# A change to a kernel

A Trainium2 kernel in Tile. Each change is traced through the code before it is run; then its result is given, and at the end why.

## The inputs

From the reference program:

~~~python
D_MODEL = 1024
BATCH = 1
SEQ = 2048
DEPTH = 1
DEC_BATCH = 8
DEC_SEQ = 8
PAST_LEN = 16384
PAGE_SIZE = 128
H_A = 8
DK_A = 128
DV_A = 128
QK_A = H_A * DK_A
D_A = H_A * DV_A
CHUNK = 64
D_B = 1024
CONV_W = 31
PLE_DIM = 256
EPS = 1e-6
SPLIT_SIZES = (QK_A, QK_A, D_A, D_A, D_B, D_B, D_B, D_MODEL, D_MODEL)
N_IN = sum(SPLIT_SIZES)
SPLIT_POINTS = tuple(int(v) for v in np.cumsum(SPLIT_SIZES)[:-1])
kernel_name = "hybrid_hgrn2_conformer_step"
_first_inputs = setup_inputs
_narrow_inputs = setup_inputs
~~~

The reference program's inputs, by name, type and shape:

~~~text
x_prompt: float32 [1, 2048, 1024]
x_sample: float32 [8, 8, 1024]
state_hgrn: float32 [1, 8, 8, 128, 128]
state_conv: float32 [1, 8, 30, 1024]
p_prompt: float32 [1, 1, 2048, 256]
p_sample: float32 [1, 8, 8, 256]
lb_param: float32 [1, 1024]
norm_mix: float32 [1, 1024]
w_in: float32 [1, 1024, 9216]
b_in: float32 [1, 9216]
gnorm_a: float32 [1, 1024]
w_br_a: float32 [1, 1024, 1024]
conv_w: float32 [1, 31, 1024]
conv_b: float32 [1, 1024]
ln_g: float32 [1, 1024]
ln_b: float32 [1, 1024]
w_br_b: float32 [1, 1024, 1024]
w_o: float32 [1, 1024, 1024]
w_ple: float32 [1, 256, 1024]
w_ple_gate: float32 [1, 1024, 1024]
norm_ple: float32 [1, 1024]
norm_final: float32 [1024]
~~~

## The kernel

This version passes the check below. Parts that the changes do not touch are left out, as marked.

~~~python
import bisect
from contextlib import ExitStack
import concourse.bass as bass
import concourse.tile as tile
from concourse import mybir
from concourse._compat import with_exitstack
from concourse.masks import make_identity
F32 = mybir.dt.float32
F32R = mybir.dt.float32r
I32 = mybir.dt.int32
AF = mybir.ActivationFunctionType
ALU = mybir.AluOpType
PSUM = bass.MemoryType.PSUM
DRAM = bass.MemoryType.DRAM
P = 128
KB = 8
D = 1024
NH = 8
SEQ = 2048
NS = 64
T = SEQ + NS
HALF = 1024
G = 512
CW = 31
EPS = 1e-6
TAP_RATIO = 1.6
RAW_LAG = 1
KTS = 7.7
SIN = 1.0
LVT = ((2.0, (1, 2)), (4.25, (4, 8, 16)), (5.4, (32, 64)))
XS = 48
VEC_AT = 6
FILL_PRIO = 0
LNT = (-0.4, 2, 2.6, 4, 5, 8, 8.1, 9.6, 9.1, 10.5)
# ... lines 35 to 37 left out
LAST_W = 0.3
# ... lines 39 to 42 left out
XON = 4.0
EDGE_W = -0.6
EDGE0 = -2.5
EDGE1 = 3.0
START = [(0, 0, "norm", 2), (0, 0, "norm", 3), (0, 3, "turn", 2), (0, 4, "norm", 4), (0, 5, "turn", 3), (0, 7, "norm", 5),
         (1, 3, "turn", 4), (1, 3, "norm", 6), (2, 0, "turn", 5), (2, 1, "norm", 7), (2, 5, "turn", 6), (3, 1, "turn", 7)]
NV = 4
PAIR = 8
WGN = 8
WG0 = 0.4
WG1 = 0.32
WGL = 1.6
MORE = 2
SUMB = 4
SQB = 4
DGB = 1
WO0 = 0.8
WO1 = 0.7
WOL = 3.4
VEC_U = 0
MASK_U = 2
XOUT0 = 24
XOUT_STEP = 10
XIN0 = 7
XIN1 = 12
GATE_BUFS = 4
UNIT_OF = {"q": 0, "f": 1, "v": 2, "za": 3, "ga": 4, "gb": 5, "zb": 6, "ma": 7, "mb": 8}
def view(t, off, dims):
    return bass.AP(t.tensor, t.offset + off, [list(t.ap[0])] + [list(d) for d in dims])
def f32(ap):
    return ap.bitcast(F32)
@with_exitstack
def tile_hybrid_step(
# ... lines 76 to 81 left out
):
# ... lines 83 to 87 left out
    dram = ctx.enter_context(tc.tile_pool(name="dram", bufs=1, space=DRAM))
    g_dr = dram.tile([D, T], F32, name="g_dr")
    cv_dr = dram.tile([D, T], F32, name="cv_dr")
    zb_dr = dram.tile([D, T], F32, name="zb_dr")
    ma_dr = dram.tile([D, T], F32, name="ma_dr")
    am_dr = dram.tile([D, 2, T], F32, name="am_dr")
    xt_dr = dram.tile([D, HALF + NS], F32, name="xt_dr")
    mg_dr = dram.tile([D, T], F32, name="mg_dr")
    const = ctx.enter_context(tc.tile_pool(name="const", bufs=1))
    xres = ctx.enter_context(tc.tile_pool(name="xres", bufs=1))
    st12 = ExitStack()
    wp = st12.enter_context(tc.tile_pool(name="wp", bufs=3, side="right"))
    stg = st12.enter_context(tc.tile_pool(name="stg", bufs=5, side="right"))
    ps_mm = st12.enter_context(tc.tile_pool(name="ps_mm", bufs=3, space=PSUM))
    st1 = ExitStack()
    c1 = st1.enter_context(tc.tile_pool(name="c1", bufs=1))
    h2 = st1.enter_context(tc.tile_pool(name="h2", bufs=2))
    h1 = st1.enter_context(tc.tile_pool(name="h1", bufs=1))
    xp = st1.enter_context(tc.tile_pool(name="xp", bufs=3))
    sm = st1.enter_context(tc.tile_pool(name="sm", bufs=4))
    ps_1 = st1.enter_context(tc.tile_pool(name="ps_1", bufs=1, space=PSUM))
    nmix = c1.tile([P, D], F32, name="nmix")
    ident = const.tile([P, P], F32, name="ident")
    make_identity(nc, ident)
    mhalf = const.tile([P, 1], F32, name="mhalf")
    nc.vector.memset(mhalf, -0.5)
    lead = const.tile([P, 16], F32, name="lead")
    nc.vector.memset(lead, 0.0)
    X = {}
    def x_alloc(slot, cap=None, second=False):
        cap = cap or (512, 576)[slot]
        if slot == 0:
            X[slot] = tuple(xres.tile([P, KB, cap], F32R, tag=f"x0{e}", name=f"x0{e}") for e in "hl")
        else:
            X[slot] = tuple(
                view(xres.tile([P, KB * 576 + 64], F32R, tag=f"x1{e}", name=f"x1{e}"),
                     XS * second, [[cap, KB], [1, cap]]) for e in "hl")
    xt = {}
    def x_load(b):
        n = P if b < 16 else NS
        t = xp.tile([P, D], F32, tag="xt", name="xt", bufs=4)
        xt[b] = t
        src = x_prompt[0, b * P:(b + 1) * P, :] if b < 16 else x_s2
        nc.sync.dma_start(out=t[0:n], in_=src)
    def x_norm(b):
        n = P if b < 16 else NS
        t = xt[b]
        ss = sm.tile([P, 2], F32, tag="xss", name="xss")
        for e in range(2):
            junk = h1.tile([P, G], F32, tag="kt", name="junk")
            nc.scalar.activation(out=junk[0:n], in_=t[0:n, e * G:(e + 1) * G], func=AF.Square, accum_out=ss[0:n, e:e + 1])
        rs = sm.tile([P, 1], F32, tag="xrs", name="xrs")
# ... lines 140 to 145 left out
    def x_turn(b, e, tags):
        xh, xl = X[b // 4 % 2]
        pt = ps_1.tile([P, 4, P], F32, tag=tags[turns[0] % len(tags)], name="xtr")
        turns[0] += 1
        for i in range(4):
            k = 4 * e + i
            nc.tensor.transpose(pt[:, i, :], xt[b][:, P * k:P * (k + 1)], ident)
        c = slice(P * (b % 4), P * (b % 4 + 1))
        h, l = xh[:, 4 * e:4 * e + 4, c], xl[:, 4 * e:4 * e + 4, c]
        nc.scalar.activation(out=h, in_=pt, func=AF.Copy)
        nc.vector.tensor_tensor(out=l, in0=pt, in1=f32(h), op=ALU.subtract)
    xo = {}
    def x_turn_out(b, e):
        n = P if b < 16 else NS
        if e == 0:
            xo[b] = xp.tile([P, KB, P], F32, tag="xt", name="xo", bufs=4)
        pt = ps_mm.tile([P, 4, P], F32, tag="mm", name="xtr")
        for i in range(4):
            k = 4 * e + i
            nc.tensor.transpose(pt[:, i, 0:n], xt[b][0:n, P * k:P * (k + 1)], ident[0:n, 0:n])
        nc.scalar.activation(out=xo[b][:, 4 * e:4 * e + 4, 0:n], in_=pt[:, :, 0:n], func=AF.Copy)
        if e:
            t0 = P * b - HALF
            nc.scalar.dma_start(out=xt_dr[:, t0:t0 + n].rearrange("(k p) t -> p k t", p=P), in_=xo[b][:, :, 0:n])
    def x_in(slot, e):
        if e == 0:
            x_alloc(slot, second=True)
        t0, n = ((0, 512), (512, 576))[slot]
        nc.sync.dma_start(
            out=f32(X[slot][1][:, 4 * e:4 * e + 4, 0:n]),
            in_=xt_dr[G * e:G * (e + 1), t0:t0 + n].rearrange("(k p) t -> p k t", p=P))
    def x_split(slot, k):
        h, l = X[slot][0][:, k, :], X[slot][1][:, k, :]
        nc.scalar.activation(out=h, in_=f32(l), func=AF.Copy)
        nc.vector.tensor_tensor(out=l, in0=f32(l), in1=f32(h), op=ALU.subtract)
# ... lines 181 to 183 left out
    raw0 = wp.tile([P, KB, P], F32, tag="raw", name="raw", bufs=2)
    nc.sync.dma_start(out=raw0, in_=w_in[0][:, D:D + P].rearrange("(k p) c -> p k c", p=P))
    x_load(2)
    x_load(3)
    every = ("tr", "ab", "kv", "o")
    x_alloc(0)
    x_alloc(1)
    vrow = h1.tile([P, P], F32, tag="sg", name="vrow")
    def load_vec(i):
        if i == 0:
            nc.gpsimd.dma_start(out=vrow[0:72], in_=b_in[0].rearrange("(r c) -> r c", c=P))
        elif i == 7:
            nc.gpsimd.dma_start(out=cw_r, in_=conv_w[0])
        else:
            vec = (gnorm_a, conv_b, ln_g, ln_b, norm_ple, lb_param)[i - 1]
            nc.gpsimd.dma_start(out=vrow[64 + 8 * i:72 + 8 * i], in_=vec[0].rearrange("(r c) -> r c", c=P))
    cw_r = view(h2.tile([P, 2, 576], F32, tag="kq", name="cw_r"), 0, [[1, D]])[0:CW]
    for i in range(NV):
        load_vec(i)
    vcol = const.tile([P, P], F32, name="vcol")
    onest = const.tile([P, P], F32, name="onest")
    lbv = c1.tile([P, NH], F32, name="lbv")
    oml = c1.tile([P, NH], F32, name="oml")
    lmx = c1.tile([P, NH], F32, name="lmx")
    cw = c1.tile([P, KB, 32], F32, name="cw")
    dmask = c1.tile([P, 32], F32, name="dmask")
    smask = c1.tile([NS, 8], F32, name="smask")
    lmask = {h: c1.tile([P, 16], I32, name=f"lmask{h}") for h in (1, 2, 4, 8, 16)}
    def bias(kind, j):
        c = UNIT_OF[kind] * 8 + j
        return vcol[:, c:c + 1]
    def vc(i, j):
        c = 72 + 8 * i + j
        return vcol[:, c:c + 1]
    GNA, CB, LNG, LNB, NPLE, LBP = range(6)
    def set_vectors():
        tr = ps_1.tile([P, G], F32, tag="tr", name="tr")
        nc.tensor.transpose(tr[:, 0:120], vrow[0:120], ident[0:120, 0:120])
        for j in range(KB):
            nc.tensor.transpose(tr[:, 128 + 32 * j:128 + 32 * j + CW], cw_r[:, P * j:P * (j + 1)], ident[0:CW, 0:CW])
        nc.vector.tensor_copy(vcol[:, 0:120], tr[:, 0:120])
        nc.vector.tensor_copy(
# ... lines 226 to 235 left out
    def set_masks():
        nc.vector.memset(onest, 1.0 / D)
        nc.vector.tensor_reduce(
            out=dmask, in_=ident.rearrange("p (a t) -> p t a", t=32), axis=mybir.AxisListType.X, op=ALU.add)
        for h, m in lmask.items():
            nb = 16 // h
            red = c1.tile([P, 16], F32, name="red", tag="red", bufs=2)
            nc.vector.tensor_reduce(
                out=red[:, 0:nb], in_=dmask.rearrange("p (b e i) -> p b e i", e=2, i=h)[:, :, 0, :],
                axis=mybir.AxisListType.X, op=ALU.add)
            nc.vector.tensor_copy(
                m.rearrange("p (b i) -> p b i", i=h), red[:, 0:nb].unsqueeze(2).broadcast_to([P, nb, h]))
        nc.vector.tensor_reduce(
            out=smask, in_=ident[0:NS, 0:NS].rearrange("p (b i) -> p b i", i=8), axis=mybir.AxisListType.X, op=ALU.add)
    lvl = [c1.tile([P, 2, 576], F32, name=f"lvl{i}") for i in range(3)]
    at = c1.tile([P, 4, P], F32, name="at")
    at_s = c1.tile([NS, NS], F32, name="at_s")
    qm = c1.tile([P, 8, NS], F32, name="qm")
    s_all = c1.tile([P, NH, P], F32, name="s_all")
    tails = c1.tile([P, NH, 30], F32, name="tails")
    d32p = ps_1.tile([P, 5, 96], F32, name="d32p")
    nc.vector.memset(d32p, 0.0)
    for t in (lvl[0], lvl[1], lvl[2], at, at_s, qm, tails):
# ... lines 259 to 262 left out
        def __init__(self, n, block, xs, c0, evac, extra=0.0):
            self.n, self.block, self.xs, self.c0, self.evac = n, block, xs, c0, evac
            self.pre, self.mid, self.post, self.loads = [], {}, [], None
            self.i = len(units)
            units.append(self)
            clock.append(clock[-1] + n / 512.0 + extra)
    blocks = []
    class Block:
        def __init__(self, src):
            self.src = src
            self.i = len(blocks)
            self.raw = self.hi = self.lo = None
            blocks.append(self)
    def load_raw(b):
        b.raw = wp.tile([P, KB, P], F32, tag="raw", name="raw", bufs=2)
        nc.sync.dma_start(out=b.raw, in_=b.src.rearrange("(k p) c -> p k c", p=P))
    def split_w(b):
        b.hi = wp.tile([P, KB, P], F32R, tag="whi", name="whi")
        b.lo = wp.tile([P, KB, P], F32R, tag="wlo", name="wlo")
        nc.scalar.activation(out=b.hi, in_=b.raw, func=AF.Copy)
        nc.vector.tensor_tensor(out=b.lo, in0=b.raw, in1=f32(b.hi), op=ALU.subtract)
        b.raw = None
# ... lines 285 to 287 left out
    def store(out, in_, lag=0):
        if lag:
            pend.append((now[0] + lag, out, in_))
        else:
            nc.scalar.dma_start(out=out, in_=in_)
    def flush(i):
        keep = [e for e in pend if e[0] > i]
        for e in pend:
            if e[0] <= i:
                nc.scalar.dma_start(out=e[1], in_=e[2])
        pend[:] = keep
    def at_time(t, fn, prio=2):
        todo.append((t, prio, len(todo), fn))
    s_state = {}
    def lvl_row(h):
        i = (h.bit_length() - 1) % 6
        return lvl[i // 2][:, i % 2, :]
    class Hgrn:
        def __init__(self, j, tok0, smp):
            self.j, self.tok0, self.smp = j, tok0, smp
            self.n = 576 if smp else 512
            self.m = 5 if smp else 4
            self.kq = self.rp = self.v = self.za = None
        def alloc_kq(self):
            if self.kq is None:
                self.kq = h2.tile([P, 2, 576], F32, tag="kq", name="kq")
                self.rp = h2.tile([P, 2, 576], F32, tag="rp", name="rp")
                nc.gpsimd.memset(self.rp[:, 0, 0:self.n], 1.0)
        def evac_f(self, ps, o, n):
            self.alloc_kq()
            nc.scalar.activation(out=self.rp[:, 1, o:o + n], in_=ps[:, 0:n], func=AF.Sigmoid, bias=bias("f", self.j))
        def evac_q(self, ps, o, n):
            nc.scalar.activation(out=self.kq[:, 1, o:o + n], in_=ps[:, 0:n], func=AF.Silu, bias=bias("q", self.j))
        def evac_v(self, ps, o, n):
            if o == 0:
                self.vt = h1.tile([P, 576], F32, tag="vt", name="vt")
            nc.scalar.activation(out=self.vt[:, o:o + n], in_=ps[:, 0:n], func=AF.Identity, bias=bias("v", self.j))
        def evac_za(self, ps, o, n):
            if o == 0:
                self.za = h2.tile([P, 576], F32, tag="za", name="za")
            nc.scalar.activation(out=self.za[:, o:o + n], in_=ps[:, 0:n], func=AF.Silu, bias=bias("za", self.j))
        def v_turn(self):
            self.v = h2.tile([P, 4, P], F32, tag="v", name="v")
            pt = ps_1.tile([P, G], F32, tag="tr", name="vtr")
            for c in range(4):
                nc.tensor.transpose(pt[:, P * c:P * (c + 1)], self.vt[:, P * c:P * (c + 1)], ident)
            nc.scalar.activation(out=self.v, in_=pt.rearrange("p (c d) -> p c d", c=4), func=AF.Copy)
        def v_turn_sample(self):
            self.vs = h1.tile([NS, P], F32, tag="vs", name="vs")
            pt = ps_1.tile([P, G], F32, tag="tr", name="vtr")
            nc.tensor.transpose(pt[0:NS, 0:P], self.vt[:, 512:576], ident)
            nc.scalar.activation(out=self.vs, in_=pt[0:NS, 0:P], func=AF.Copy)
            self.s0 = xp.tile([P, 8, P], F32, tag="xt", name="s0", bufs=4)
            nc.sync.dma_start(out=self.s0, in_=state_hgrn[0, :, self.j].rearrange("b k v -> k b v"))
            self.vm = xp.tile([NS, 8, P], F32, tag="xt", name="vm", bufs=4)
            nc.gpsimd.tensor_tensor(
                out=self.vm, in0=self.vs.unsqueeze(1).broadcast_to([NS, 8, P]),
                in1=smask.unsqueeze(2).broadcast_to([NS, 8, P]), op=ALU.mult)
        def prep(self):
            n, j = self.n, self.j
            f = self.rp[:, 1, 0:n]
            nc.vector.tensor_scalar(
                out=f, in0=f, scalar1=oml[:, j:j + 1], scalar2=lbv[:, j:j + 1], op0=ALU.mult, op1=ALU.add)
            nc.scalar.activation(out=self.kq[:, 0, 0:n], in_=f, func=AF.Identity, scale=-1.0, bias=1.0)
            nc.vector.tensor_scalar(out=f, in0=f, scalar1=1e-30, scalar2=None, op0=ALU.max)
        def grow(self, h):
            n = self.n if h <= 4 else 512
            nb = n // (2 * h)
            io = view(self.rp, 0, [[576 + h, 2], [2 * h, nb], [1, h]])
            tt = view(self.rp, 576 + 2 * h - 1, [[-h, 2], [2 * h, nb], [0, h]])
            nc.vector.tensor_tensor(out=io, in0=io, in1=tt, op=ALU.mult)
        def decay(self, h):
            n = self.n if h <= 4 else 512
            nb = n // (2 * h)
            lv = lvl_row(h)
            if h == 1:
                o = view(lv, 1, [[2, n // 2]])
                a, b = (view(t, 577, [[2, n // 2]]) for t in (self.kq, self.rp))
            else:
                o = view(lv, 0, [[h, 2], [2 * h, nb], [1, h]])
                a, b = (view(t, 0, [[576 + h, 2], [2 * h, nb], [1, h]]) for t in (self.kq, self.rp))
            nc.vector.tensor_tensor(out=o, in0=a, in1=b, op=ALU.mult)
        def chunks(self, h):
            for c in range(4):
                yield c, 4
            if self.smp and h <= 4:
                yield 4, 2
        def mm_diag(self):
            for c, nq in self.chunks(0):
                for b in range(nq):
                    o = P * c + 32 * b
                    nc.tensor.matmul(
                        d32p[32 * b:32 * b + 32, c, 0:32], lhsT=self.kq[:, 0, o:o + 32], rhs=self.kq[:, 1, o:o + 32],
                        start=True, stop=True)
        def mm_level(self, h):
            lv = lvl_row(h)
            kk = self.kq[:, 0, :] if h == 1 else lv
            if h == 16:
                self.ab = ps_1.tile([P, 4, P], F32, tag="ab", name="ab")
# ... lines 387 to 402 left out
        def evac_diag(self):
            m = self.m
            self.d32 = h1.tile([P, 5, 32], F32, tag="d32", name="d32")
            nc.vector.tensor_tensor(
                out=self.d32[:, 0:m], in0=d32p[:, 0:m, 0:32], in1=dmask.unsqueeze(1).broadcast_to([P, m, 32]),
                op=ALU.mult)
        def evac_level(self, h):
            m = 4 if h > 4 else self.m
            nb = 16 // h
            src = (view(self.ab, 0, [[P, 4], [16, 1], [1, 16]]) if h == 16 else
                   view(d32p, 16 + 16 * h.bit_length(), [[96, m], [h, nb], [1, h]]))
            nc.vector.copy_predicated(
                view(self.d32, h, [[32, m], [2 * h, nb], [1, h]]),
                view(lmask[h], 0, [[0, m], [h, nb], [1, h]]),
                src)
        def gather(self):
            for b in range(4):
                r = slice(32 * b, 32 * b + 32)
                nc.scalar.activation(out=at[r, :, r], in_=self.d32[r, 0:4, :], func=AF.Copy)
            for b in range(2):
                nc.scalar.activation(
                    out=at[64 * b:64 * b + 32, :, 64 * b + 32:64 * b + 64],
                    in_=self.ab[64 * b:64 * b + 32, :, 64 * b + 32:64 * b + 64], func=AF.Copy)
            nc.scalar.activation(out=at[0:64, :, 64:P], in_=self.ab[0:64, :, 64:P], func=AF.Copy)
            if self.smp:
                for b in range(2):
                    r = slice(32 * b, 32 * b + 32)
                    nc.scalar.activation(out=at_s[r, r], in_=self.d32[r, 4, :], func=AF.Copy)
        def final(self):
            n = self.n
            nc.vector.tensor_tensor(
                out=self.kq[:, :, 0:n], in0=self.kq[:, :, 0:n], in1=self.rp[:, :, 0:n], op=ALU.mult)
            if self.smp:
                nc.vector.tensor_copy(
                    view(qm, 0, [[72, 8], [1, 8]]), self.kq[:, 1, 512:576].rearrange("p (b i) -> p b i", i=8))
        def k_turn(self):
            self.kt = h1.tile([P, 4, P], F32, tag="kt", name="kt")
            pt = ps_1.tile([P, G], F32, tag="tr", name="ktr")
            for c in range(4):
                nc.tensor.transpose(pt[:, P * c:P * (c + 1)], self.kq[:, 0, P * c:P * (c + 1)], ident)
            nc.scalar.activation(out=self.kt, in_=pt.rearrange("p (c d) -> p c d", c=4), func=AF.Copy)
        def k_turn_sample(self):
            self.kts = h1.tile([NS, P], F32, tag="kts", name="kts")
            pt = ps_1.tile([P, G], F32, tag="tr", name="ktr")
            nc.tensor.transpose(pt[0:NS, 0:P], self.kq[:, 0, 512:576], ident)
            nc.scalar.activation(out=self.kts, in_=pt[0:NS, 0:P], func=AF.Copy)
        def mm_kv(self):
            self.kv = ps_1.tile([P, 4, P], F32, tag="kv", name="kv")
            for c in range(4):
                nc.tensor.matmul(self.kv[:, c, :], lhsT=self.kt[:, c, :], rhs=self.v[:, c, :], start=True, stop=True)
        def chain(self):
            j = self.j
            prev = s_state.get(j)
            st = h2.tile([P, 4, P], F32, tag="st", name="st")
            self.s = [prev]
            for c in range(4):
# ... lines 459 to 461 left out
                if prev is None:
                    nc.vector.tensor_copy(out, self.kv[:, c, :])
                else:
                    nc.vector.scalar_tensor_tensor(
                        out=out, in0=prev, scalar=self.rp[:, 1, P * c + P - 1:P * c + P], in1=self.kv[:, c, :],
                        op0=ALU.mult, op1=ALU.add)
                prev = out
# ... lines 469 to 472 left out
        def mm_o(self):
            self.o = ps_1.tile([P, 4, P], F32, tag="o", name="o")
            for c in range(4):
                last = self.s[c] is None
                nc.tensor.matmul(self.o[:, c, :], lhsT=at[:, c, :], rhs=self.v[:, c, :], start=True, stop=last)
                if not last:
                    nc.tensor.matmul(
                        self.o[:, c, :], lhsT=self.kq[:, 1, P * c:P * (c + 1)], rhs=self.s[c], start=False, stop=True)
        def norm(self, o, n, m):
            ss = sm.tile([P, 4], F32, tag="oss", name="oss")
            on = h1.tile([P, 4, P], F32, tag="on", name="on")
            for c in range(m):
                nc.scalar.activation(out=on[0:n, c, :], in_=o[0:n, c, :], func=AF.Square, accum_out=ss[0:n, c:c + 1])
            rs = sm.tile([P, 4], F32, tag="ors", name="ors")
# ... lines 487 to 490 left out
            for c in range(m):
                nc.scalar.activation(out=on[0:n, c, :], in_=o[0:n, c, :], func=AF.Copy, scale=rs[0:n, c:c + 1])
            return on
        def norm_o(self):
            self.on = self.norm(self.o, P, 4)
        def turn_o(self):
            j, t0 = self.j, self.tok0
            pt = ps_1.tile([P, G], F32, tag="tr", name="otr")
            for c in range(4):
                nc.tensor.transpose(pt[:, P * c:P * (c + 1)], self.on[:, c, :], ident)
            g = stg.tile([P, 576], F32, tag="st", name="gst")
            nc.vector.scalar_tensor_tensor(
                out=g[:, 0:G], in0=pt, scalar=vc(GNA, j), in1=self.za[:, 0:G], op0=ALU.mult, op1=ALU.mult)
            store(g_dr[P * j:P * (j + 1), t0:t0 + G], g[:, 0:G], 1)
        def sample_o(self):
            self.os = ps_1.tile([P, 4, P], F32, tag="o", name="os")
            o = self.os[0:NS, 0, :]
            nc.tensor.matmul(o, lhsT=at_s, rhs=self.vs, start=True, stop=False)
            for b in range(8):
                nc.tensor.matmul(o, lhsT=qm[:, b, :], rhs=self.s0[:, b, :], start=False, stop=(b == 7))
        def sample_decay(self):
            dl = self.rp[:, 1, 512:576].rearrange("p (b i) -> p b i", i=8)[:, :, 7:8]
            nc.gpsimd.tensor_tensor(out=self.s0, in0=self.s0, in1=dl.broadcast_to([P, 8, P]), op=ALU.mult)
        def sample_state(self, e):
            kv = ps_1.tile([P, 4, P], F32, tag="kv", name="kvs")
            nc.tensor.matmul(
                kv.rearrange("p b v -> p (b v)"), lhsT=self.kts,
                rhs=self.vm[:, 4 * e:4 * e + 4, :].rearrange("p b v -> p (b v)"), start=True, stop=True)
            s0 = self.s0[:, 4 * e:4 * e + 4, :]
            nc.vector.tensor_tensor(out=s0, in0=s0, in1=kv, op=ALU.add)
            if e:
                store(nh_s[0, :, self.j].rearrange("b k v -> k b v"), self.s0, 1)
        def sample_norm(self):
            self.ons = self.norm(self.os, NS, 1)
        def sample_turn(self):
            j = self.j
            pt = ps_1.tile([P, G], F32, tag="tr", name="otr")
            nc.tensor.transpose(pt[:, 0:NS], self.ons[0:NS, 0, :], ident[0:NS, 0:NS])
            g = stg.tile([P, 576], F32, tag="st", name="gst")
            nc.vector.scalar_tensor_tensor(
                out=g[:, 0:NS], in0=pt[:, 0:NS], scalar=vc(GNA, j), in1=self.za[:, 512:576], op0=ALU.mult, op1=ALU.mult)
            store(g_dr[P * j:P * (j + 1), SEQ:T], g[:, 0:NS], 1)
        def plan(self, t0, tv):
            smp = self.smp
            ev = []
            def put(t, *fns):
                for fn in fns:
                    at_time(t0 + t, fn, 0)
            put(0.0, self.prep)
            for i, h in enumerate((1, 2, 4, 8, 16, 32, 64)):
                put(0.75 * i, lambda h=h: self.decay(h), lambda h=h: self.grow(h))
            for t, hs in LVT:
# ... lines 543 to 566 left out
    class Conv:
        def __init__(self, j, tok0, smp):
            self.j, self.tok0, self.smp = j, tok0, smp
            self.u = None
        def evac_gb(self, ps, n):
            self.sg = h1.tile([P, G], F32, tag="sg", name="sg")
            nc.scalar.activation(out=self.sg[:, 0:n], in_=ps[:, 0:n], func=AF.Sigmoid, bias=bias("gb", self.j))
        def evac_ga(self, ps, o, n):
            j = self.j
            if self.u is None:
                self.u = h2.tile([P, 30 + G], F32, tag="u", name="u")
# ... lines 578 to 580 left out
                if self.smp:
                    self.us = h1.tile([P, 8, 38], F32, tag="us", name="us")
# ... lines 583 to 595 left out
        def taps(self, i0, i1):
            j = self.j
            if i0 == 0:
                self.acc = h2.tile([P, G], F32, tag="acc", name="acc")
# ... lines 600 to 609 left out
        def state_load(self):
            j = self.j
            self.sc = []
            for e in range(2):
                r = stg.tile([P, 576], F32, tag="st", name="scr")[0:120, 0:P]
                nc.sync.dma_start(
                    out=r, in_=state_conv[0, 4 * e:4 * e + 4, :, P * j:P * (j + 1)].rearrange("b r c -> (b r) c"))
                self.sc.append(r)
        def state_in(self):
            pt = ps_mm.tile([P, G], F32, tag="mm", name="sctr")
            for e in range(2):
                nc.tensor.transpose(pt[:, 120 * e:120 * (e + 1)], self.sc[e], ident[0:120, 0:120])
            nc.scalar.activation(
                out=self.us[:, :, 0:30], in_=pt[:, 0:240].rearrange("p (b r) -> p b r", r=30), func=AF.Copy)
        def state_copy(self):
            self.so = stg.tile([P, 576], F32, tag="st", name="sco")[:, 0:240].rearrange("p (e r) -> p e r", e=2)
            nc.scalar.activation(
                out=self.so.rearrange("p e (b r) -> p (e b) r", r=30), in_=self.us[:, :, 8:38], func=AF.Copy)
        def state_out(self):
            j = self.j
            pt = ps_mm.tile([P, G], F32, tag="mm", name="sctr")
# ... lines 631 to 633 left out
            r = stg.tile([P, 576], F32, tag="st", name="sct")[0:120]
# ... lines 635 to 640 left out
        def sample_taps(self, i0, i1):
            j = self.j
            if i0 == 0:
                self.accs = h1.tile([P, 8, 8], F32, tag="accs", name="accs")
# ... lines 645 to 654 left out
        def plan_state(self, t0):
            at_time(t0 - 1.5, self.state_load)
            at_time(t0 + SIN, self.state_in)
            at_time(t0 + SIN + 1, self.state_copy)
            at_time(t0 + SIN + 2, self.state_out)
            for i in range(0, CW, 2):
                at_time(t0 + 2 + 0.2 * i, lambda a=i, b=min(i + 2, CW): self.sample_taps(a, b))
# ... lines 662 to 676 left out
    def spill(dr, j, func, kind, ps, t0, n):
        s = stg.tile([P, 576], F32, tag="st", name="sp")
        nc.scalar.activation(out=s[:, 0:n], in_=ps[:, 0:n], func=func, bias=bias(kind, j))
        store(dr[P * j:P * (j + 1), t0:t0 + n], s[:, 0:n])
# ... lines 681 to 746 left out
    class GLoad:
        def __init__(self, slot, t0, n):
            self.slot, self.t0, self.n = slot, t0, n
            self.parts = []
        def load(self, pool, tag, shape, bufs, k0, k1, o, n):
            self.load_to(pool.tile(shape, F32, tag=tag, name="gl", bufs=bufs), shape, k0, k1, o, n)
        def load_to(self, t, shape, k0, k1, o, n):
            v = view(t, 0, [[shape[-1] if len(shape) == 3 else n, k1 - k0], [1, n]])
            t0 = self.t0 + o
            nc.sync.dma_start(out=v, in_=g_dr[P * k0:P * k1, t0:t0 + n].rearrange("(k p) t -> p k t", p=P))
            self.parts.append((v, k0, k1, o, n))
        def split(self, k):
            xh, xl = X[self.slot]
            for v, k0, k1, o, n in self.parts:
                if k0 <= k < k1:
                    nc.scalar.activation(out=xh[:, k, o:o + n], in_=v[:, k - k0, :], func=AF.Copy)
                    nc.vector.tensor_tensor(
                        out=xl[:, k, o:o + n], in0=v[:, k - k0, :], in1=f32(xh[:, k, o:o + n]), op=ALU.subtract)
    def evac_a(dm, t0, n):
        rows = slice(P * dm, P * (dm + 1))
        box = {}
        def pre():
            box["m"] = stg.tile([P, 576], F32, tag="st", name="mal")
            nc.sync.dma_start(out=box["m"][:, 0:n], in_=ma_dr[rows, t0:t0 + n])
        def evac(ps):
            s = box["m"][:, 0:n]
            nc.vector.tensor_tensor(out=s, in0=ps[:, 0:n], in1=s, op=ALU.mult)
            store(am_dr[rows, 1, t0:t0 + n], s, 1)
        return pre, evac
    def evac_b(dm, t0, n):
        rows = slice(P * dm, P * (dm + 1))
        box = {}
        def pre():
            box["m"] = p2["io"].tile([P, 2, G], F32, tag="gate", name="gate", bufs=GATE_BUFS)
            nc.sync.dma_start(out=box["m"][:, :, 0:n], in_=am_dr[rows, :, t0:t0 + n])
        def evac(ps):
            m, a = box["m"][:, 0, 0:n], box["m"][:, 1, 0:n]
            nc.vector.tensor_tensor(out=m, in0=ps[:, 0:n], in1=m, op=ALU.mult)
            nc.vector.tensor_tensor(out=a, in0=m, in1=a, op=ALU.add)
            store(mg_dr[rows, t0:t0 + n], a, 1)
        return pre, evac
# ... lines 788 to 805 left out
    def open_p2():
        flush(10 ** 6)
        st1.close()
        st2 = ExitStack()
        p2["st"] = st2
        p2["sb"] = st2.enter_context(tc.tile_pool(name="p2", bufs=1, reuse_waits="tile"))
        p2["io"] = st12.enter_context(tc.tile_pool(name="p2r", bufs=1, side="right", reuse_waits="tile"))
        p2["ps"] = st2.enter_context(tc.tile_pool(name="p2ps", bufs=1, space=PSUM, reuse_waits="tile"))
        p2["mm"] = p2["ps"], MORE
    def cv_slot(wide):
        return ("cvw", [P, KB, 320], 2) if wide else ("cv", [P, KB, 256], 4)
    class LnGroup:
        def __init__(self, slot, t0, n):
            self.slot, self.t0, self.n = slot, t0, n
        def load(self):
            n, t0 = self.n, self.t0
            tag, shape, bufs = cv_slot(t0 in (256, 1280, 1792))
            self.cv = p2["sb"].tile(shape, F32, tag=tag, name="cv", bufs=bufs)
            nc.sync.dma_start(out=self.cv[:, :, 0:n], in_=cv_dr[:, t0:t0 + n].rearrange("(k p) t -> p k t", p=P))
        def mean(self, i):
            n = self.n
            if i == 0:
                self.sum = p2["sb"].tile([P, 320], F32, tag="sum", name="sum", bufs=SUMB)
            c = slice(0, P) if i == 0 else slice(P, n)
            nc.vector.tensor_reduce(
                out=self.sum[:, c], in_=self.cv[:, :, c].rearrange("p k t -> p t k"), axis=mybir.AxisListType.X,
                op=ALU.add)
        def mean_mm(self):
            n = self.n
            self.mu = p2["ps"].tile([P, 320], F32, tag="mu", name="mu")
            nc.tensor.matmul(self.mu[:, 0:n], lhsT=onest, rhs=self.sum[:, 0:n], start=True, stop=True)
        def center(self):
            n = self.n
            self.sum = p2["sb"].tile([P, 320], F32, tag="sum", name="sum", bufs=SUMB)
            for k in range(KB):
                c = self.cv[:, k, 0:n]
                nc.vector.tensor_tensor(out=c, in0=c, in1=self.mu[:, 0:n], op=ALU.subtract)
                if k == 0:
                    nc.scalar.activation(out=self.sum[:, 0:n], in_=c, func=AF.Square)
                else:
                    sq = p2["sb"].tile([P, 320], F32, tag="sq", name="sq", bufs=SQB)
                    nc.scalar.activation(out=sq[:, 0:n], in_=c, func=AF.Square)
                    nc.gpsimd.tensor_tensor(out=self.sum[:, 0:n], in0=self.sum[:, 0:n], in1=sq[:, 0:n], op=ALU.add)
        def chunks(self):
            return [(i, min(P, self.n - P * i)) for i in range((self.n + P - 1) // P)]
        def var_mm(self):
            self.vr = p2["ps"].tile([P, 4], F32, tag="vr", name="vr")
            for i, m in self.chunks():
                nc.tensor.matmul(
                    self.vr[0:m, i:i + 1], lhsT=self.sum[:, P * i:P * i + m], rhs=onest[:, 0:1], start=True, stop=True)
        def rstd(self):
            self.diag = p2["sb"].tile([P, 3, P], F32, tag="diag", name="diag", bufs=DGB)
            v = p2["sb"].tile([P, 4], F32, tag="v4", name="v4", bufs=2)
# ... lines 859 to 868 left out
        def rstd_mm(self):
            self.rs = p2["ps"].tile([P, 320], F32, tag="rs", name="rs")
            for i, m in self.chunks():
                nc.tensor.matmul(
                    self.rs[:, P * i:P * i + m], lhsT=onest[0:m], rhs=self.diag[0:m, i, 0:m], start=True, stop=True)
        def load_z(self):
            n, t0 = self.n, self.t0
            self.z = p2["sb"].tile([P, KB, 320], F32, tag="zb", name="zb")
            nc.sync.dma_start(out=self.z[:, :, 0:n], in_=zb_dr[:, t0:t0 + n].rearrange("(k p) t -> p k t", p=P))
        def scale(self):
            n = self.n
            for k in range(KB):
                c = self.cv[:, k, 0:n]
                nc.vector.tensor_tensor(out=c, in0=c, in1=self.rs[:, 0:n], op=ALU.mult)
                nc.scalar.activation(out=c, in_=c, func=AF.Silu, scale=vc(LNG, k), bias=vc(LNB, k))
                nc.gpsimd.tensor_tensor(out=c, in0=c, in1=self.z[:, k, 0:n], op=ALU.mult)
        def split(self, k):
            n = self.n
            xh, xl = X[self.slot]
            o = self.t0 - (0, 512, 1024, 1536)[min(self.t0 // 512, 3)]
            c = self.cv[:, k, 0:n]
            nc.scalar.activation(out=xh[:, k, o:o + n], in_=c, func=AF.Copy)
            nc.vector.tensor_tensor(out=xl[:, k, o:o + n], in0=c, in1=f32(xh[:, k, o:o + n]), op=ALU.subtract)
    def x_steps(steps, tags):
        for i, at, op, b in steps:
            u = units[i]
            if op == "load":
                u.mid.setdefault(at, []).append(lambda b=b: x_load(b))
            elif op == "norm":
                u.mid.setdefault(at, []).append(lambda b=b: x_norm(b))
            else:
                u.mid.setdefault(at, []).append(lambda b=b: x_turn(b, 0, tags))
                u.mid.setdefault(at + 2, []).append(lambda b=b: x_turn(b, 1, tags))
# ... lines 902 to 945 left out
    def fill(slot, first_use, parts, second=False):
        last = max(u.i for u in units[:first_use] if u.xs == slot)
        us = units[last + 1:first_use]
        pieces = [(p, k) for p in parts for k in range(KB)]
        at_time(clock[us[0].i], lambda: x_alloc(slot, second=second), 0)
        for i, (p, k) in enumerate(pieces):
            at_time(clock[us[i * len(us) // len(pieces)].i], lambda p=p, k=k: p.split(k), FILL_PRIO)
    def next_use(slot, i):
        return next(u.i for u in units[i:] if u.xs == slot)
# ... lines 955 to 959 left out
    def big_load(src, k, e):
        r = stg.tile([P, 576], F32, tag="st", name="bwr")[:, 0:G]
        nc.sync.dma_start(out=r, in_=src[P * k:P * (k + 1), G * e:G * (e + 1)])
        late["r", e, k] = r
    def big_split(hi, lo, k, e):
        r = late["r", e, k]
        nc.scalar.activation(out=hi[:, k, 0:G], in_=r, func=AF.Copy)
        nc.vector.tensor_tensor(out=lo[:, k, 0:G], in0=r, in1=f32(hi[:, k, 0:G]), op=ALU.subtract)
    def open_p3():
        flush(10 ** 6)
        p2["st"].close()
        p2["mm"] = st12.enter_context(tc.tile_pool(name="p3ps", bufs=1, space=PSUM, reuse_waits="tile")), MORE + 2
        pool = ctx.enter_context(tc.tile_pool(name="p3w", bufs=1, reuse_waits="tile"))
        late["wo"] = [(pool.tile([P, KB, G], F32R, name=f"woh{e}"), pool.tile([P, KB, G], F32R, name=f"wol{e}"))
                    for e in range(2)]
        late["io"] = pool
    def load_wo(e, k):
        big_load(w_o[0], k, e)
    def load_wg(k):
        big_load(w_ple_gate[0], k, 0)
    def split_wg(k):
        if k == 0:
            x_alloc(0, G)
        big_split(X[0][0], X[0][1], k, 0)
    def split_wo(e, k):
        big_split(late["wo"][e][0], late["wo"][e][1], k, e)
    class Out:
        def __init__(self, i, b):
            self.i, self.b = i, b
            self.pair = b == 16
            self.last = i == 16
            self.n = NS if self.pair else P
        def load_m(self):
            b, n = self.b, self.n
            self.mr = late["io"].tile([P, KB, P], F32, tag="mgr", name="mgr", bufs=2)[:, :, 0:n]
            nc.sync.dma_start(out=self.mr, in_=mg_dr[:, b * P:b * P + n].rearrange("(k p) t -> p k t", p=P))
        def split_m(self):
            n = self.n
            io = late["io"] if self.i % 2 == 0 else p3
            t = io.tile([P, 2 * KB, P], F32R, tag="mgi", name="mgi", bufs=1)
            self.mh, self.ml = t[:, 0:KB], t[:, KB:2 * KB]
            lo = self.mh[:, :, n:2 * n] if self.pair else self.ml
            nc.scalar.activation(out=self.mh[:, :, 0:n], in_=self.mr, func=AF.Copy)
            nc.vector.tensor_tensor(out=lo, in0=self.mr, in1=f32(self.mh[:, :, 0:n]), op=ALU.subtract)
        def load(self):
            b, n = self.b, self.n
            self.h = p3.tile([P, D], F32, tag="h", name="h", bufs=3)
            nc.sync.dma_start(out=self.h[0:n], in_=x_prompt[0, b * P:(b + 1) * P, :] if b < 16 else x_s2)
        def load_p(self):
            b, n = self.b, self.n
            self.p = p3.tile([P, 256], F32, tag="p", name="p")
            nc.sync.dma_start(out=self.p[0:n], in_=p_prompt[0, 0, b * P:(b + 1) * P, :] if b < 16 else p_s2)
        def gemm(self, lh, ll, w, e, kn, sl=None):
            ps = ps3.tile([P, G], F32, tag="ps", name="ps")
            s = slice(0, G) if sl is None else sl
            ops = ((lh, w[0]), (lh, w[1])) if self.pair else ((lh, w[0]), (lh, w[1]), (ll, w[0]))
            for k in range(kn):
                for i, (a, c) in enumerate(ops):
                    nc.tensor.matmul(
                        ps, lhsT=a[:, k, :], rhs=c[:, k, s],
                        start=(k == 0 and i == 0), stop=(k == kn - 1 and i == len(ops) - 1))
            return ps
        def join(self, ps):
            n = self.n
            t = p3.tile([P, G], F32, tag="bwr", name="join")
            nc.vector.tensor_copy(t[0:n], ps[n:2 * n])
            nc.vector.tensor_tensor(out=t[0:n], in0=ps[0:n], in1=t[0:n], op=ALU.add)
            return t
        def out_proj(self, e):
            n = self.n
            ps = self.gemm(self.mh, self.ml, wo[e], e, KB)
            h = self.h[0:n, e * G:(e + 1) * G]
            nc.vector.tensor_tensor(out=h, in0=ps[0:n], in1=h, op=ALU.add)
            if self.pair:
                nc.vector.tensor_tensor(out=h, in0=ps[n:2 * n], in1=h, op=ALU.add)
            self.square(e)
            if e == 0:
                return
            rs = self.rstd()
            self.hs = p3.tile([P, D], F32, tag="hs", name="hs", bufs=1)
            nc.vector.tensor_scalar(out=self.hs[0:n], in0=self.h[0:n], scalar1=rs[0:n], scalar2=None, op0=ALU.mult)
        def turn_p(self):
            n = self.n
            self.ph = p3.tile([P, 2, P], F32R, tag="ph", name="ph", bufs=2)
            self.pl = p3.tile([P, 2, P], F32R, tag="pl", name="pl", bufs=2)
            pt = ps3.tile([P, 4, P], F32, tag="ps", name="pt")
            for i in range(2):
                nc.tensor.transpose(pt[:, i, 0:n], self.p[0:n, P * i:P * (i + 1)], ident[0:n, 0:n])
            lo = self.ph[:, :, n:2 * n] if self.pair else self.pl
            nc.scalar.activation(out=self.ph[:, :, 0:n], in_=pt[:, 0:2, 0:n], func=AF.Copy)
            nc.vector.tensor_tensor(
                out=lo, in0=pt[:, 0:2, 0:n], in1=f32(self.ph[:, :, 0:n]), op=ALU.subtract)
        def turn(self):
            n = self.n
            if not self.last:
                self.th = p3.tile([P, KB, P], F32R, tag="th", name="th", bufs=1)
                self.tl = p3.tile([P, KB, P], F32R, tag="tl", name="tl", bufs=1)
            else:
                t = p3.tile([P, 2 * KB, P], F32R, tag="mgi", name="thl", bufs=1)
                self.th, self.tl = t[:, 0:KB], t[:, KB:2 * KB]
            lo = self.th[:, :, n:2 * n] if self.pair else self.tl
            for e in range(2):
                pt = ps3.tile([P, 4, P], F32, tag="ps", name="pt")
                for i in range(4):
                    k = 4 * e + i
                    nc.tensor.transpose(pt[:, i, 0:n], self.hs[0:n, P * k:P * (k + 1)], ident[0:n, 0:n])
                for i in range(4):
                    k = 4 * e + i
                    nc.scalar.activation(out=self.th[:, k, 0:n], in_=pt[:, i, 0:n], func=AF.Copy, scale=vc(NPLE, k))
                for i in range(4):
                    k = 4 * e + i
                    nc.vector.scalar_tensor_tensor(
                        out=lo[:, k, :], in0=pt[:, i, 0:n], scalar=vc(NPLE, k), in1=f32(self.th[:, k, 0:n]),
                        op0=ALU.mult, op1=ALU.subtract)
        def gate(self, e):
# ... lines 1075 to 1082 left out
            g = p3.tile([P, G], F32, tag="g", name="g")
# ... lines 1084 to 1099 left out
        def square(self, e):
            n = self.n
            if e == 0:
                self.ss = p3.tile([P, 2], F32, tag="ss", name="ss", bufs=4)
            junk = p3.tile([P, G], F32, tag="g", name="junk")
            nc.scalar.activation(
                out=junk[0:n], in_=self.h[0:n, e * G:(e + 1) * G], func=AF.Square, accum_out=self.ss[0:n, e:e + 1])
        def rstd(self):
            n, ss = self.n, self.ss
            rs = p3.tile([P, 1], F32, tag="rs3", name="rs3", bufs=4)
            nc.gpsimd.tensor_tensor(out=rs[0:n], in0=ss[0:n, 0:1], in1=ss[0:n, 1:2], op=ALU.add)
            nc.gpsimd.tensor_scalar(out=rs[0:n], in0=rs[0:n], scalar1=1.0 / D, scalar2=EPS, op0=ALU.mult, op1=ALU.add)
            nc.gpsimd.tensor_tensor(out=rs[0:n], in0=rs[0:n], in1=mhalf[0:n], op=ALU.pow)
            return rs
    outs = [Out(i, b) for i, b in enumerate([*range(PAIR), 16, *range(PAIR, 16)])]
# ... lines 1115 to 1118 left out
    def ln_plan(g, t0):
        steps = (g.load, lambda: g.mean(0), lambda: g.mean(1), g.mean_mm, g.center, g.var_mm, g.rstd, g.rstd_mm,
                 g.load_z, g.scale)
        for dt, fn in zip(LNT, steps):
            at_time(t0 + dt, fn)
# ... lines 1124 to 1155 left out
    for i, u in enumerate(units):
# ... lines 1157 to 1163 left out
        if "mm" in p2 and i % (3 + p2["mm"][1]) >= 3:
            ps = p2["mm"][0].tile([P, G], F32, tag="mm", name="mm", bufs=p2["mm"][1])
        else:
            ps = ps_mm.tile([P, G], F32, tag="mm", name="mm")
# ... lines 1168 to 1185 left out
    ps3 = ctx.enter_context(tc.tile_pool(name="ps3", bufs=8, space=PSUM, reuse_waits="tile"))
    p3 = ctx.enter_context(tc.tile_pool(name="p3", bufs=2, reuse_waits="tile"))
    outs[1].split_m()
    nfin = p3.tile([P, D], F32, name="nfin", bufs=1)
    wph = p3.tile([P, 2, D], F32R, name="wph", bufs=1)
    wpl = p3.tile([P, 2, D], F32R, name="wpl", bufs=1)
    def split_late(src, hi, lo, i):
        r = p3.tile([P, G], F32, tag=("bwr", "g")[i % 2], name="bwr")
        nc.sync.dma_start(out=r, in_=src)
        nc.scalar.activation(out=hi, in_=r, func=AF.Copy)
        nc.vector.tensor_tensor(out=lo, in0=r, in1=f32(hi), op=ALU.subtract)
    def ple_weights():
        for k in range(2):
            for e in range(2):
                c = slice(G * e, G * (e + 1))
                split_late(w_ple[0][P * k:P * (k + 1), c], wph[:, k, c], wpl[:, k, c], e)
    def gate_weights(e, ks):
        if wg[e] is None:
            if e or not WGN:
                x_alloc(e, G)
            wg[e] = X[e]
        for k in ks:
            split_late(w_ple_gate[0][P * k:P * (k + 1), G * e:G * (e + 1)], wg[e][0][:, k, :], wg[e][1][:, k, :], k)
    def out_proj(b):
        for e in range(2):
            outs[b].out_proj(e)
    def gate(b):
        for e in range(2):
            outs[b].gate(e)
    outs[0].load()
    outs[0].load_p()
    outs[1].load()
    out_proj(0)
    outs[2].load_m()
    ple_weights()
    outs[1].load_p()
    gate_weights(0, range(WGN, 8))
    outs[1].out_proj(0)
    outs[0].turn_p()
    outs[0].turn()
    outs[1].out_proj(1)
    outs[2].split_m()
    gate_weights(1, range(0, 8))
    nc.sync.dma_start(out=nfin, in_=norm_final.rearrange("(a d) -> a d", a=1).broadcast_to([P, D]))
    outs[2].load()
    outs[3].load_m()
    gate(0)
    outs[1].turn_p()
    for b in range(1, 16):
        outs[b].turn()
        outs[b + 1].load_p()
        out_proj(b + 1)
        if b < 15:
            outs[b + 2].split_m()
            outs[b + 2].load()
            if b < 14:
                outs[b + 3].load_m()
            gate(b)
            outs[b + 1].turn_p()
    outs[16].turn_p()
    outs[15].gate(0)
    outs[16].turn()
    outs[15].gate(1)
    gate(16)
_INS = ['x_prompt', 'x_sample', 'state_hgrn', 'state_conv', 'p_prompt', 'p_sample', 'lb_param', 'norm_mix', 'w_in',
        'b_in', 'gnorm_a', 'w_br_a', 'conv_w', 'conv_b', 'ln_g', 'ln_b', 'w_br_b', 'w_o', 'w_ple', 'w_ple_gate',
        'norm_ple', 'norm_final']
_OUTS = [((1, 2048, 1024), 'float32'), ((8, 8, 1024), 'float32'), ((1, 1, 8, 128, 128), 'float32'),
         ((1, 1, 30, 1024), 'float32'), ((1, 8, 8, 128, 128), 'float32'), ((1, 8, 30, 1024), 'float32')]
def kernel(**inputs):
# ... lines 1256 to 1262 left out
    for name in _INS:
        a = _np.ascontiguousarray(inputs[name])
        arrays[f"in_{name}_dram"] = a
        args.append(nc.dram_tensor(f"in_{name}_dram", a.shape, _mybir.dt.from_np(a.dtype), kind="ExternalInput").ap())
    for i, (shape, dtype) in enumerate(_OUTS):
        dt = _mybir.dt.from_np(_np.dtype(dtype))
        args.append(nc.dram_tensor(f"out_{i}_dram", shape, dt, kind="ExternalOutput").ap())
# ... lines 1270 to 1274 left out
~~~

## The check

Each version is built for the chip and then run in the instruction-level simulator with its race detector on. The run must end, and the outputs must be finite and agree with the reference within bounds. A version can fail by a data race, a semaphore race, a deadlock, NaN or inf, wrong values, a read of memory that it has not written, or a refusal by the build. The simulator fills memory that was never written with NaN and refuses most reads of bytes that still belong to an earlier tile. Tile gives a tile its slot at its first write; tiles of one tag take their slots in the order in which the code first writes them, while other ready work may be reordered; a deadlock over slots is found when the kernel is built.

## Change 1, to the kernel above

~~~diff
--- before.py
+++ after.py
@@ -69,6 +69,8 @@
 UNIT_OF = {"q": 0, "f": 1, "v": 2, "za": 3, "ga": 4, "gb": 5, "zb": 6, "ma": 7, "mb": 8}
 def view(t, off, dims):
     return bass.AP(t.tensor, t.offset + off, [list(t.ap[0])] + [list(d) for d in dims])
+def sixteens(t):
+    return t.rearrange("p (g t) -> p g t", t=32)[:, :, 0:16]
 def f32(ap):
     return ap.bitcast(F32)
 @with_exitstack
@@ -207,7 +209,7 @@
     lmx = c1.tile([P, NH], F32, name="lmx")
     cw = c1.tile([P, KB, 32], F32, name="cw")
     dmask = c1.tile([P, 32], F32, name="dmask")
-    smask = c1.tile([NS, 8], F32, name="smask")
+    smask = c1.tile([P, 2], F32, name="smask")
     lmask = {h: c1.tile([P, 16], I32, name=f"lmask{h}") for h in (1, 2, 4, 8, 16)}
     def bias(kind, j):
         c = UNIT_OF[kind] * 8 + j
@@ -246,16 +248,18 @@
             nc.vector.tensor_copy(
                 m.rearrange("p (b i) -> p b i", i=h), red[:, 0:nb].unsqueeze(2).broadcast_to([P, nb, h]))
         nc.vector.tensor_reduce(
-            out=smask, in_=ident[0:NS, 0:NS].rearrange("p (b i) -> p b i", i=8), axis=mybir.AxisListType.X, op=ALU.add)
+            out=smask, in_=dmask.rearrange("p (x e i) -> p e x i", e=2, i=8), axis=mybir.AxisListType.XY, op=ALU.add)
     lvl = [c1.tile([P, 2, 576], F32, name=f"lvl{i}") for i in range(3)]
     at = c1.tile([P, 4, P], F32, name="at")
     at_s = c1.tile([NS, NS], F32, name="at_s")
     qm = c1.tile([P, 8, NS], F32, name="qm")
+    ks = c1.tile([P, P], F32, name="ks")
+    vg = c1.tile([P, P], F32, name="vg")
     s_all = c1.tile([P, NH, P], F32, name="s_all")
     tails = c1.tile([P, NH, 30], F32, name="tails")
     d32p = ps_1.tile([P, 5, 96], F32, name="d32p")
     nc.vector.memset(d32p, 0.0)
-    for t in (lvl[0], lvl[1], lvl[2], at, at_s, qm, tails):
+    for t in (lvl[0], lvl[1], lvl[2], at, at_s, qm, ks, vg, tails):
         nc.vector.memset(t, 0.0)
     units = []
     clock = [0.0]
@@ -322,6 +326,10 @@
             if o == 0:
                 self.vt = h1.tile([P, 576], F32, tag="vt", name="vt")
             nc.scalar.activation(out=self.vt[:, o:o + n], in_=ps[:, 0:n], func=AF.Identity, bias=bias("v", self.j))
+            if o + n > G:
+                nc.scalar.activation(
+                    out=sixteens(vg), in_=ps[:, G - o:n].rearrange("p (g t) -> p g t", g=4), func=AF.Identity,
+                    bias=bias("v", self.j))
         def evac_za(self, ps, o, n):
             if o == 0:
                 self.za = h2.tile([P, 576], F32, tag="za", name="za")
@@ -336,13 +344,14 @@
             self.vs = h1.tile([NS, P], F32, tag="vs", name="vs")
             pt = ps_1.tile([P, G], F32, tag="tr", name="vtr")
             nc.tensor.transpose(pt[0:NS, 0:P], self.vt[:, 512:576], ident)
+            nc.tensor.transpose(pt[:, P:2 * P], vg, ident)
             nc.scalar.activation(out=self.vs, in_=pt[0:NS, 0:P], func=AF.Copy)
             self.s0 = xp.tile([P, 8, P], F32, tag="xt", name="s0", bufs=4)
             nc.sync.dma_start(out=self.s0, in_=state_hgrn[0, :, self.j].rearrange("b k v -> k b v"))
-            self.vm = xp.tile([NS, 8, P], F32, tag="xt", name="vm", bufs=4)
-            nc.gpsimd.tensor_tensor(
-                out=self.vm, in0=self.vs.unsqueeze(1).broadcast_to([NS, 8, P]),
-                in1=smask.unsqueeze(2).broadcast_to([NS, 8, P]), op=ALU.mult)
+            self.vm = h1.tile([P, 2, P], F32, tag="vm", name="vm")
+            nc.vector.tensor_tensor(
+                out=self.vm, in0=pt[:, P:2 * P].unsqueeze(1).broadcast_to([P, 2, P]),
+                in1=smask.unsqueeze(2).broadcast_to([P, 2, P]), op=ALU.mult)
         def prep(self):
             n, j = self.n, self.j
             f = self.rp[:, 1, 0:n]
@@ -433,6 +442,7 @@
             nc.vector.tensor_tensor(
                 out=self.kq[:, :, 0:n], in0=self.kq[:, :, 0:n], in1=self.rp[:, :, 0:n], op=ALU.mult)
             if self.smp:
+                nc.vector.tensor_copy(sixteens(ks), self.kq[:, 0, 512:576].rearrange("p (g t) -> p g t", g=4))
                 nc.vector.tensor_copy(
                     view(qm, 0, [[72, 8], [1, 8]]), self.kq[:, 1, 512:576].rearrange("p (b i) -> p b i", i=8))
         def k_turn(self):
@@ -442,10 +452,10 @@
                 nc.tensor.transpose(pt[:, P * c:P * (c + 1)], self.kq[:, 0, P * c:P * (c + 1)], ident)
             nc.scalar.activation(out=self.kt, in_=pt.rearrange("p (c d) -> p c d", c=4), func=AF.Copy)
         def k_turn_sample(self):
-            self.kts = h1.tile([NS, P], F32, tag="kts", name="kts")
+            self.kts = h1.tile([P, P], F32, tag="kts", name="kts")
             pt = ps_1.tile([P, G], F32, tag="tr", name="ktr")
-            nc.tensor.transpose(pt[0:NS, 0:P], self.kq[:, 0, 512:576], ident)
-            nc.scalar.activation(out=self.kts, in_=pt[0:NS, 0:P], func=AF.Copy)
+            nc.tensor.transpose(pt[:, 0:P], ks, ident)
+            nc.scalar.activation(out=self.kts, in_=pt[:, 0:P], func=AF.Copy)
         def mm_kv(self):
             self.kv = ps_1.tile([P, 4, P], F32, tag="kv", name="kv")
             for c in range(4):
@@ -513,9 +523,9 @@
             nc.gpsimd.tensor_tensor(out=self.s0, in0=self.s0, in1=dl.broadcast_to([P, 8, P]), op=ALU.mult)
         def sample_state(self, e):
             kv = ps_1.tile([P, 4, P], F32, tag="kv", name="kvs")
-            nc.tensor.matmul(
-                kv.rearrange("p b v -> p (b v)"), lhsT=self.kts,
-                rhs=self.vm[:, 4 * e:4 * e + 4, :].rearrange("p b v -> p (b v)"), start=True, stop=True)
+            for i in range(2):
+                r = slice(64 * e + 32 * i, 64 * e + 32 * i + 32)
+                nc.tensor.matmul(kv[:, 2 * i:2 * i + 2, :], lhsT=self.kts[r], rhs=self.vm[r], start=True, stop=True)
             s0 = self.s0[:, 4 * e:4 * e + 4, :]
             nc.vector.tensor_tensor(out=s0, in0=s0, in1=kv, op=ALU.add)
             if e:
@@ -1216,7 +1226,6 @@
     outs[0].load_p()
     outs[1].load()
     out_proj(0)
-    outs[2].load_m()
     ple_weights()
     outs[1].load_p()
     gate_weights(0, range(WGN, 8))
@@ -1224,8 +1233,9 @@
     outs[0].turn_p()
     outs[0].turn()
     outs[1].out_proj(1)
+    gate_weights(1, range(0, 8))
+    outs[2].load_m()
     outs[2].split_m()
-    gate_weights(1, range(0, 8))
     nc.sync.dma_start(out=nfin, in_=norm_final.rearrange("(a d) -> a d", a=1).broadcast_to([P, D]))
     outs[2].load()
     outs[3].load_m()
~~~

### Trace

1. The hunks, in order:
   - `sixteens(t)`: a view of a 128-wide tile as 4 groups of 32 columns, taking the first 16 of each.
   - `smask`: [64, 8] becomes [P, 2] in `c1`.
   - `set_masks`: `smask` is reduced from `dmask` over XY instead of from `ident`.
   - New `c1` tiles `ks` and `vg`, [P, P], memset to 0.
   - `evac_v`: a second ScalarE write, of the sample columns, into `vg`.
   - `v_turn_sample`: an extra transpose of `vg` into `pt[:, P:2 * P]`. `vm` moves from pool `xp`, tag "xt", to `h1`, tag "vm", shape [P, 2, P], written by VectorE.
   - `final`: a copy into `sixteens(ks)`.
   - `k_turn_sample`: `kts` grows to [P, P], transposed from `ks`.
   - `sample_state`: one K = 64 matmul over 512 columns becomes two K = 32 matmuls over 256 columns each.
   - Phase 3: `outs[2].load_m()` moves after `gate_weights(1, ...)`, and `gate_weights(1, ...)` moves ahead of `outs[2].split_m()`.

2. Mask values. `dmask[p, t]` is the sum over a of `ident[p, 32a + t]`, so it is 1 where p % 32 == t. In `"p (x e i) -> p e x i"` with e=2, i=8, x is 2 and t = 16x + 8e + i. Reducing x and i leaves [P, 2], which matches `smask`. For p % 32 = 0..7 the value is (1, 0); for 8..15, (0, 1); rows 16..31 repeat that, where the data must be zero. `dmask` is written by the first reduce of `set_masks`, on the same VectorE and in front, and Tile adds the wait for that read.

3. Does `vg` receive the right columns? The condition is `o + n > G`, the source `ps[:, G - o:n]`. If the 576 tokens come as o=0, n=288 and o=288, n=288, the first gives 288 and is skipped; the second gives 576 and takes `ps[:, 224:288]`, 64 columns. If they come as 512 and 64, the second takes `ps[:, 0:64]`. A 512-token head never exceeds 512. The 64 columns as (4, 16) go to columns 32g + 0..15, tokens 16g..16g+15, two samples of 8. Columns 32g+16..31 keep the memset zero, since no other printed line writes them. The shapes [P, 4, 16] agree.

4. `v_turn_sample`. `pt` is [P, 512], one bank; the transposes write columns 0:128 (partitions 0:64) and 128:256 (all partitions). Both transposes contract over 128 partitions, so they use the full set of rows and run in program order. The VectorE multiply has one PSUM tensor (`pt`) and one SBUF tensor (`smask`), which the Trainium skill's PSUM page allows: at most one tensor input from PSUM. ScalarE reads the same bank for `vs`, and Tile orders two engines on one bank. `vm[32g + t, s, :]` is then v of token 16g + t where sample s of the pair owns it, else zero. Every partition of `vm` is written, rows 16..31 as 0 times the mask. Closed by the zeros in `vg`.

5. `final` and `k_turn_sample`. The copy into `sixteens(ks)` follows the multiply that produces `self.kq[:, 0, 512:576]`; both are VectorE and Tile gives the wait. The transpose of the whole `ks` writes `pt[:, 0:P]`, all 128 partitions, and the ScalarE copy fills all of `kts`. Row 32g + t holds k of token 16g + t; rows 16..31 of each group are zero. No unwritten byte is read.

6. Are `ks`, `vg` and `vm` overwritten between heads? Each has one copy. The order of `final`, `k_turn_sample` and `v_turn_sample` between heads is in `plan`, which is partly left out. The neighbours `vt`, `vs`, `kts` and `qm` are also single and have the same producers or readers; the last reader of `vm` is `sample_state(1)`. Whether the next head's `v_turn_sample` comes first in code cannot be seen. This remains a possibility and no more.

7. `sample_state`, run by hand. The output tile is `kv`, [P, 4, P] F32, 4 × 128 × 4 = 2048 bytes per partition: exactly one bank.
   - e=0, i=0: `r` = 0:32, `lhsT=self.kts[0:32]`, `rhs=self.vm[0:32]`, output `kv[:, 0:2, :]`.
   - e=0, i=1: `r` = 32:64, output `kv[:, 2:4, :]`.
   - e=1: `r` = 64:96 and 96:128, the same two column ranges.
   
   Group 2e + i holds samples 4e + 2i and 4e + 2i + 1, so the arithmetic addresses the right states. Starts 0, 32, 64 and 96 are legal row positions. 256 columns fit a bank. `start=True` on the second clears the bits of the bank but not the data, and nothing accumulates later, so sums are not lost that way.

8. Do the two matmuls of one e run at the same time? The first occupies row tile (0, 0), the second (32, 0): distinct row groups, with K = 32 each. The Trainium skill's tensor engine page states that small-K matmuls at distinct row groups run concurrently, starting about 4 ns apart. Each streams 256 columns, far more than 4 ns. Both have M = 128 and write partitions 0..127 of the same bank, so they meet in all four bank × quadrants.

9. Does anything separate them? They are consecutive TensorE instructions in a two-trip Python loop with no reader between; the VectorE add comes after both. Their outputs are disjoint columns, so no data dependency arises. Tile gives two TensorE instructions of one bank queue order only, which is not enough across row tiles. The PSUM page of the Trainium skill says that two TensorE writes from different row tiles of one tiling mode into one bank × quadrant raise the collision error, and that software must synchronise them. Disjoint columns do not help, since the conflict goes by bank. A finding: an unordered pair in one PSUM bank.

10. Compare other same-bank writers. `mm_diag` uses `self.kq[:, 0, o:o + 32]` with K = 128 and differs only in output partitions, which are column tiles; these may share a bank. `sample_o` mixes `at_s` (K = 64, rows 0..63) and `qm` (K = 128) in one output, but their row sets overlap, so the array cannot hold them side by side as separate row tiles. The old `sample_state` was a single matmul. The new pair is thus the first printed one with disjoint row groups in one bank. Between e=0 and e=1 the tag "kv" is reallocated after the VectorE add, so that boundary is ordered.

11. Phase 3. `outs[2].load_m` still precedes `outs[2].split_m`, and `outs[3].load_m` still follows. Tag "mgr" has 2 slots; `outs[0]` and `outs[1]` were split before `outs[2]` takes one, `outs[1].split_m()` in print. `split_m` for i=2 takes `late["io"]` "mgi", last read in `out_proj(0)`, already issued. `gate_weights(1, ...)` writes `X[1]` and the "bwr" and "g" tags, and is still before `gate(0)`. No read is moved ahead of its writer.

12. Space. `c1` gains 1024 bytes for `ks` and `vg`; `h1` gains 1024 for `vm`; `kts` is 512 bytes per partition as before. The total cannot be formed from the printed lines, and growth is about 2 KiB.

13. Weighing. The values, masks and zero padding trace correctly. The decisive fault is in `nc.tensor.matmul(kv[:, 2 * i:2 * i + 2, :], lhsT=self.kts[r], ...)`: two row tiles into one bank with nothing ordering them, on every schedule and from the first sample head. The order of `vm` reuse ranks below it as only possible, as does space. The forecast is a PSUM bank conflict between the two TensorE writes.

Verdict before the run: it fails with a data race (chance of passing: 10 in 100).

### Result

The version failed with a data race.

~~~text
PsumBankConflict: PSUM bank conflict (core 0): PE WRITE(kvs_9934) and the earlier PE WRITE(kvs_9934) both use PSUM bank 6, partitions 0-31, and nothing orders them: the earlier instruction is PE instruction #6612 and engine PE is only synchronized with PE instructions through #6555. PSUM collision: two Tensor Engine matmuls from different row tiles (stationary operands at SBUF partitions 0 and 32, tiling mode 32x128) write the same PSUM bank quadrant (partitions 0-127 and 0-127) without ordering. The PE array runs different row tiles of one tiling mode concurrently; on trn2 this is NRT error 1004 (PSUM_COLLISION) at 4 or more fp32 columns per matmul and silently wrong sums at 1-2 columns.
Prior Instruction I-9935 :  PE Matmult wait:S[DVE_49]>=1208 out=[dt.float32@kvs_9934_set:[[512, 128], [1, 256]]] in=[dt.float32@vm_9203_set:[[256, 32], [1, 256]], dt.float32@kts_9836_set:[[128, 32], [1, 128]]] start_tensor_calc=True stop_tensor_calc=True tile_size=(32, 128) tile_position=(0, 0) 
Current Instruction I-9936 :  PE Matmult out=[dt.float32@kvs_9934_set+256:[[512, 128], [1, 256]]] in=[dt.float32@vm_9203_set+8192:[[256, 32], [1, 256]], dt.float32@kts_9836_set+4096:[[128, 32], [1, 128]]] start_tensor_calc=True stop_tensor_calc=True tile_size=(32, 128) tile_position=(32, 0)  update:S[PE_49]+=34
~~~

## Trying a fix

Step 9 found it: I-9935 and I-9936 are `sample_state`'s trips i=0 and i=1, row tiles (0, 0) and (32, 0), both writing kvs_9934 in bank 6. One `kv` tile and one add per trip supply the missing order without another bank.

~~~diff
--- before.py
+++ after.py
@@ -523,10 +523,10 @@
             nc.gpsimd.tensor_tensor(out=self.s0, in0=self.s0, in1=dl.broadcast_to([P, 8, P]), op=ALU.mult)
         def sample_state(self, e):
-            kv = ps_1.tile([P, 4, P], F32, tag="kv", name="kvs")
             for i in range(2):
+                kv = ps_1.tile([P, 2, P], F32, tag="kv", name="kvs")
                 r = slice(64 * e + 32 * i, 64 * e + 32 * i + 32)
-                nc.tensor.matmul(kv[:, 2 * i:2 * i + 2, :], lhsT=self.kts[r], rhs=self.vm[r], start=True, stop=True)
-            s0 = self.s0[:, 4 * e:4 * e + 4, :]
-            nc.vector.tensor_tensor(out=s0, in0=s0, in1=kv, op=ALU.add)
+                nc.tensor.matmul(kv, lhsT=self.kts[r], rhs=self.vm[r], start=True, stop=True)
+                s0 = self.s0[:, 4 * e + 2 * i:4 * e + 2 * i + 2, :]
+                nc.vector.tensor_tensor(out=s0, in0=s0, in1=kv, op=ALU.add)
             if e:
                 store(nh_s[0, :, self.j].rearrange("b k v -> k b v"), self.s0, 1)
~~~

Tag "kv" has one slot, so each tile's matmul waits for the VectorE add that read the previous tile, and that add waits for the earlier matmul. The four adds cover samples 0:2, 2:4, 4:6 and 6:8 once each, with no new bank. Each tile's uses end before the next, so no slot cycle arises. The failing version was already built, which speaks against lack of space; a value fault on a left-out line remains the main risk. Chance of passing: 88 in 100.

The patched version passed the check.

The pass confirms that the fault is cured in the simulator, with the values and the build intact; the patched version was not run on a chip. One slot under "kv" puts a VectorE add between consecutive tiles, so the two row tiles of one `e` no longer overlap in the array. The K = 32 split, masks and padding stay. No printed line shows a second such pair, and the phase 3 moves were not tested alone.

## Why change 1 failed

The deciding rule comes from the Trainium skill's PSUM page: different row tiles of one tiling mode may not write one bank × quadrant at the same time, and software must order them. Queue order on TensorE does not count as that order.

Before the change one K = 64 matmul, in one row tile, wrote the whole bank, so no second writer was there to meet.

By the same page a chip would be harmed too: error 1004 at 4 or more fp32 columns per matmul, and here there are 256.

The trace in hindsight. Steps 7 to 9 decided it and hold.

Step 12 holds. The old [NS, 8, P] tile took 4096 bytes per partition in one slot of the four-slot tag "xt", which stays, so its move frees nothing. The growth is 1024 bytes for `ks` and `vg` plus 1024 for `vm`, less at most 24 for `smask`, which is about 2 KiB.

Step 6 rested on the left-out lines of `plan`. The patched version leaves the masks, zero padding, single copies and phase 3 order unchanged, so its pass settles those doubts for the simulator.

To carry over. When two TensorE writes of one tiling mode come from different row tiles, as after a matmul is split along its contraction into slices that start at different 32-partition rows, check that they share no PSUM bank × quadrant or that a wait or an explicit drain orders them; disjoint columns of one bank do not separate row tiles.
